# A change to a kernel

A Trainium2 kernel in Tile. Each change is traced through the code before it is run; then its result is given, and at the end why.

## The inputs

From the reference program:

~~~python
D_MODEL = 1024
BATCH = 1
SEQ = 256
DEPTH = 2
CHUNK = 64
N_A = DEPTH // 2
N_B = DEPTH - N_A
D_FF = 2816
GMLP_WIDTH = 4 * D_MODEL
GMLP_HALF = GMLP_WIDTH // 2
GMLP_WINDOW = 128
GMLP_GROUPS = 8
GMLP_GROUP_DIM = GMLP_HALF // GMLP_GROUPS
N_HEADS = 16
HEAD_DIM = D_MODEL // N_HEADS
LEFT_CHUNKS = 8
BAND = (LEFT_CHUNKS + 1) * CHUNK
LEFT_PAD = LEFT_CHUNKS * CHUNK
MAX_REL = 4 * CHUNK
N_REL = (CHUNK - 1) + MAX_REL + 1
ALPHA = (2.0 * DEPTH) ** 0.25
BETA = (8.0 * DEPTH) ** -0.25
LN_EPS = 1e-5
N_MOD = 9
kernel_name = "hybrid_gmlp_yoco_chunk_attention_encoder"
_drawn_inputs = setup_inputs
def setup_inputs(seed: int = 0) -> dict:
    key = jax.random.key(seed)
    ks = jax.random.split(key, 24)
    D = D_MODEL
    f32 = jnp.float32
    nrm = lambda k, shape: jax.random.normal(k, shape, dtype=f32)
    v_scale = jnp.concatenate([jnp.ones((D,), f32), jnp.full((D,), BETA, f32)])
    return {
        "x": nrm(ks[0], (BATCH, SEQ, D)),
        "c": nrm(ks[1], (BATCH, D)),
        "w_ada": nrm(ks[2], (DEPTH, D, N_MOD * D)) * (0.1 * D ** -0.5),
        "b_ada": nrm(ks[3], (DEPTH, N_MOD * D)) * 0.01,
        "ln_g": 1.0 + 0.01 * nrm(ks[4], (DEPTH, 3, D)),
        "ln_b": 0.01 * nrm(ks[5], (DEPTH, 3, D)),
        "ffn_gu": nrm(ks[6], (DEPTH, 2, D, 2 * D_FF)) * D ** -0.5,
        "ffn_down": nrm(ks[7], (DEPTH, 2, D_FF, D)) * (BETA * D_FF ** -0.5),
        "gmlp_w_in": nrm(ks[8], (N_A, D, GMLP_WIDTH)) * D ** -0.5,
        "gmlp_b_in": 0.01 * nrm(ks[9], (N_A, GMLP_WIDTH)),
        "gmlp_ln_g": 1.0 + 0.01 * nrm(ks[10], (N_A, GMLP_HALF)),
        "gmlp_ln_b": 0.01 * nrm(ks[11], (N_A, GMLP_HALF)),
        "gmlp_w_s": nrm(ks[12], (N_A, GMLP_GROUPS, GMLP_WINDOW, GMLP_WINDOW)) * (0.5 * GMLP_WINDOW ** -0.5),
        "gmlp_b_s": 1.0 + 0.01 * nrm(ks[13], (N_A, GMLP_GROUPS, GMLP_WINDOW)),
        "gmlp_w_out": nrm(ks[14], (N_A, GMLP_HALF, D)) * (BETA * GMLP_HALF ** -0.5),
        "w_ada_kv": nrm(ks[15], (D, 2 * D)) * (0.1 * D ** -0.5),
        "b_ada_kv": 0.01 * nrm(ks[16], (2 * D,)),
        "w_kv": nrm(ks[17], (D, 2 * D)) * D ** -0.5 * v_scale[None, :],
        "attn_w_q": nrm(ks[18], (N_B, D, D)) * D ** -0.5,
        "attn_rel_bias": 0.5 * nrm(ks[19], (N_B, N_HEADS, N_REL)),
        "attn_w_o": nrm(ks[20], (N_B, D, D)) * (BETA * D ** -0.5),
    }
def setup_inputs(seed=0):
    import zlib
    import numpy as np
    out = dict(_drawn_inputs(seed))
    spreads = {}
    factors = {'b_ada': 8.0,
     'gmlp_b_in': 8.0,
     'gmlp_ln_g': 64.0,
     'gmlp_ln_b': 64.0,
     'gmlp_b_s': 54.774,
     'w_ada_kv': 5.077,
     'b_ada_kv': 27.216,
     'attn_rel_bias': 4.599}
    for name, (base, spread) in spreads.items():
        noise = np.random.default_rng([zlib.crc32(name.encode()), seed]).standard_normal(out[name].shape)
        drawn = base * np.exp(spread * noise) if base else spread * noise
        out[name] = __import__('jax').numpy.asarray(drawn.astype(out[name].dtype))
    for name, factor in factors.items():
        out[name] = (out[name] * factor).astype(out[name].dtype)
    return out
~~~

## The kernel

This version passes the check below.

~~~python
from contextlib import ExitStack
import concourse.bass as bass
import concourse.tile as tile
from concourse import mybir
from concourse.masks import make_identity
from concourse._compat import with_exitstack
F32 = mybir.dt.float32
F32R = mybir.dt.float32r
AF = mybir.ActivationFunctionType
ALU = mybir.AluOpType
AX = mybir.AxisListType
P = 128
D = 1024
SEQ = 256
NT = SEQ // P
KD = D // P
D_FF = 2816
GH = 2048
NG = 8
NH = 16
HD = 64
CH = 64
NREL = 320
RELW = 384
ALPHA = 4.0 ** 0.25
EPS = 1e-5
NEG = -1.0e30
HALVES = (0, 512, 1024)
ENDS = [HALVES, (0, 512, 768, 1024)]
N_RAW = 6
N_UNIT = 11
N_BIG = 18
LAG_A = 3
LAG_H = (4.5, 5)
LAG_H2 = 2
LAG_R = ((18, 22), (18, 22))
LAG_S = 1
LAG_HL = 2
LAG_K = 8
LAG_W = 8
LAG_T = 1.5
LAG_V = ((5, 8, 28, 32), (5, 9, 30, 36))
AHEAD = 6
AHEAD_H = 8
LAG_G = 8
N_WARM = (6, 28)
COLS = [(0, 1), (0, 0), (0, 4), (0, 3), (0, 7), (0, 6), (1, 1), (1, 0), ("kv", 1), ("kv", 0),
        (1, 4), (1, 3), (1, 7), (1, 6)]
N_MODS = len(COLS)
COLS += [(l, m) for l in range(2) for m in (2, 5, 8)]
SUMS = [(0, 2), (0, 4), (0, 3), (0, 5), (0, 7), (0, 6), (0, 8), (1, 1), (1, 0), ("kv", 1), ("kv", 0),
        (1, 2), (1, 4), (1, 3), (1, 5), (1, 7), (1, 6), (1, 8)]
@with_exitstack
def encoder_kernel(ctx, tc, a, out):
    nc = tc.nc
    ET = mybir.EngineType
    PSUM = bass.MemoryType.PSUM
    pool = lambda name, bufs, **kw: ctx.enter_context(tc.tile_pool(name=name, bufs=bufs, **kw))
    const = pool("const", 1)
    rawp = pool("rawp", N_RAW)
    unitp = pool("unitp", N_UNIT)
    htp = pool("htp", 8)
    bigp = pool("bigp", N_BIG)
    xp = pool("xp", 1)
    rowp = pool("rowp", 1)
    gatep = pool("gatep", 2)
    dramp = pool("dramp", 2, space=bass.MemoryType.DRAM)
    sgp = pool("sgp", 5)
    ap_ = pool("ap", 4)
    bcp = pool("bcp", 2)
    smp = pool("smp", 4)
    modp = pool("modp", 6)
    ps = pool("ps", 6, space=PSUM)
    pt = pool("pt", 2, space=PSUM)
    uid = [0]
    def nm(s):
        uid[0] += 1
        return f"{s}_{uid[0]}"
    c_row = const.tile([P, D], F32, name="c_row")
    c_raw = const.tile([P, KD], F32, name="c_raw")
    nc.sync.dma_start(out=c_raw, in_=a["c"].rearrange("o (p j) -> (o p) j", j=KD))
    X = [xp.tile([P, D], F32, name=f"X{t}") for t in range(NT)]
    c_act = const.tile([P, KD], F32, name="c_act")
    bcol = const.tile([P, len(COLS), KD], F32, name="bcol")
    ident = const.tile([P, P], F32, name="ident")
    make_identity(nc, ident)
    nc.scalar.activation(c_act, c_raw, AF.Silu)
    mhalf = const.tile([P, 1], F32, name="mhalf")
    nc.vector.memset(mhalf, -0.5)
    lncols = const.tile([P, 2, 6, KD], F32, name="lncols")
    bs_sb = const.tile([P, NG], F32, name="bs_sb")
    wsT = const.tile([P, NG, P], F32, name="wsT")
    def load_first():
        nc.sync.dma_start(out=bcol, in_=a["b_cols"])
        for sl in (slice(0, N_MODS, 2), slice(N_MODS, None)):
            nc.gpsimd.tensor_scalar(bcol[:, sl], bcol[:, sl], 1.0, None, op0=ALU.add)
    def load_x(t):
        nc.sync.dma_start(out=X[t], in_=a["x"][t * P:(t + 1) * P, :])
    def load_small():
        nc.sync.dma_start(out=lncols, in_=a["lncols"])
        nc.sync.dma_start(out=bs_sb, in_=a["b_sT"])
        nc.sync.dma_start(out=wsT, in_=a["w_sT"])
        nc.gpsimd.memset(wsT[CH:P, :, 0:CH], 0.0)
    def load_raw(srcs, p=None, tag="raw"):
        raw = (p or rawp).tile([P, D], F32, tag=tag, name=nm("raw"))
        for view, src in srcs(raw):
            nc.sync.dma_start(out=view, in_=src)
        count["loads"] += 1
        return raw
    def load_col(ci, j):
        return load_raw(lambda raw: [(raw, a["w_cols"][ci, j * P:(j + 1) * P, :])])
    def column(ci, j, m, raw):
        nc.vector.tensor_tensor_reduce(out=raw, in0=raw, in1=c_row, scale=1.0,
                                       scalar=bcol[:, ci, j:j + 1], op0=ALU.mult, op1=ALU.add,
                                       accum_out=m[:, j:j + 1])
    mods = {}
    count = {"loads": 0}
    vec = {}
    def sum_step(key, j):
        ci = COLS.index(key)
        if j == 0:
            vec[key] = modp.tile([P, KD], F32, tag="mod", name=nm("mod"))
        column(ci, j, vec[key], load_col(ci, j))
        if j == KD - 1:
            if ci < N_MODS:
                mods[key] = vec[key]
            else:
                finish_gate(key, vec[key])
    gates = []
    def finish_gate(key, m):
        if key[1] != 5:
            nc.vector.tensor_scalar(m, m, 0.5, None, op0=ALU.mult)
        row = dramp.tile([1, D], F32, tag="grow", name=nm("grow"))
        nc.gpsimd.dma_start(out=row.rearrange("o (p j) -> (o p) j", j=KD), in_=m)
        def load():
            g = gatep.tile([P, D], F32, tag="gate", name=nm("gate"))
            nc.sync.dma_start(out=g, in_=row.partition_broadcast(P))
            mods[key] = g
        gates.append((count["loads"] + LAG_G, load))
    def load_gates(all_=False):
        while gates and (all_ or count["loads"] >= gates[0][0]):
            gates.pop(0)[1]()
    sums = [(key, j) for key in SUMS for j in range(KD)]
    ada = {"rate": [(0.0, 0.0)], "credit": 0.0}
    def pump(n, quiet):
        left, rate = ada["rate"][0]
        if not quiet:
            ada["credit"] = min(ada["credit"] + n * rate, 2.0)
        if len(ada["rate"]) > 1:
            ada["rate"][0] = (left - n, rate)
            if left - n <= 0:
                ada["rate"].pop(0)
    def run_sums(full):
        if sums and ada["credit"] >= (2.0 if full else 1.0):
            ada["credit"] -= 1.0
            sum_step(*sums.pop(0))
    def need(*keys):
        while any(k in [k_ for k_, _ in sums] for k in keys):
            sum_step(*sums.pop(0))
    stream = []
    part_ = {}
    ready = {}
    now = {"hi": 0, "lo": 0, "freed": 0, "ahead": 0, "first": 0, "n": 1, "ticks": 1.0, "at": 0.0,
           "next": 0}
    def prep_hi():
        n = now["hi"]
        raw = load_raw(stream[n])
        hi = unitp.tile([P, D], F32R, tag="hi", name=nm("hi"))
        nc.scalar.copy(hi, raw)
        part_[n] = raw, hi
        now["hi"] += 1
    def prep_lo():
        n = now["lo"]
        if n == now["hi"]:
            prep_hi()
        raw, hi = part_.pop(n)
        lo = unitp.tile([P, D], F32R, tag="lo", name=nm("lo"))
        nc.vector.tensor_tensor(lo, raw, hi.bitcast(F32), op=ALU.subtract)
        ready[n] = hi, lo
        now["lo"] += 1
    def prep(to, soon=0):
        free = min(now["freed"] + N_UNIT, len(stream))
        done_ = now["lo"]
        while now["lo"] < min(soon if now["lo"] > done_ else max(int(to), soon), free):
            prep_lo()
        while now["hi"] < min(now["lo"] + 1, free):
            prep_hi()
        return now["lo"] > done_
    def get(n):
        while now["lo"] <= n:
            prep_lo()
        return ready[n]
    def begin(n, ahead=AHEAD):
        now.update(ahead=ahead, first=now["next"], n=n, ticks=NT * n, at=0.0, next=now["next"] + n)
        return range(now["first"], now["next"])
    def row_units(w, k0, nk, c0=0):
        return [lambda raw, k=k: [(raw, w[k * P:(k + 1) * P, c0:c0 + D])]
                for k in range(k0, k0 + nk)]
    def gu_units(w, c0, wd):
        wv = w.rearrange("k (s f) -> k s f", s=2)
        if wd == 512:
            return [lambda raw, k=k: [(raw.rearrange("p (s n) -> p s n", s=2),
                                       wv[k * P:(k + 1) * P, :, c0:c0 + 512])] for k in range(KD)]
        def two(raw, k):
            rv = raw.rearrange("p (q s n) -> p q s n", q=2, s=2)
            return [(rv[:, q], wv[(k + q) * P:(k + q + 1) * P, :, c0:c0 + 256]) for q in range(2)]
        return [lambda raw, k=k: two(raw, k) for k in range(0, KD, 2)]
    def new_accs(nb):
        return [ps.tile([P, 512], F32, tag="ps", name=nm("acc")) for _ in range(nb)]
    def mm_unit(accs, xs, w, ui, nk, k0=0, ns=None, cuts=HALVES):
        wh, wl = w
        nb = len(accs)
        per = 2 if nb == 1 else 1
        for q in range(per):
            k = k0 + ui * per + q
            xh, xl = xs[k]
            cols = [(accs[s][:, :cuts[q + s + 1] - cuts[q + s]], slice(cuts[q + s], cuts[q + s + 1]))
                    for s in (range(nb) if ns is None else ns)]
            for acc, sl in cols:
                nc.tensor.matmul(acc, lhsT=xh, rhs=wh[:, sl], start=k == 0, stop=False)
                nc.tensor.matmul(acc, lhsT=xh, rhs=wl[:, sl], start=False, stop=False)
            for acc, sl in cols:
                nc.tensor.matmul(acc, lhsT=xl, rhs=wh[:, sl], start=False, stop=k == nk - 1)
    late = []
    def after(n, fn, early=False):
        late.append([n, fn, early])
    def flush():
        while late:
            late.pop(0)[1]()
    def tick(n, soon=0, quiet=False, split=True):
        for e in late:
            e[0] -= n
        due = [e for e in late if e[0] <= 0]
        for e in sorted(due, key=lambda e: not e[2]):
            late.remove(e)
            e[1]()
        now["at"] += n
        full = split and prep(now["first"] + now["ahead"] + now["n"] * now["at"] / now["ticks"], soon)
        pump(n, quiet)
        if not quiet:
            run_sums(full)
        load_gates()
    def gemm_pass(t, xs, units, nk, nb=2, accs=None, k0=0, cuts=HALVES, half=None):
        accs = accs or new_accs(nb)
        for ns in ([[s] for s in range(nb)] if half else [None]):
            share = (cuts[ns[0] + 1] - cuts[ns[0]]) / D if ns else 1
            for i, n in enumerate(units):
                mm_unit(accs, xs, get(n), i, nk, k0, ns, cuts)
                if t == NT - 1 and (not ns or ns[0] == nb - 1):
                    now["freed"] = n + 1
                tick(share, n + 3 if t == 0 else 0, half is not None,
                     half is None or t == 0 or (i % 2 == 1 and i < 6))
            if half:
                half(ns[0], accs[ns[0]])
        return accs
    def split4(src, tiles, then, lag=LAG_S):
        hi, lo = tiles
        nc.scalar.copy(hi, src)
        def second():
            nc.vector.tensor_tensor(lo, src, hi.bitcast(F32), op=ALU.subtract)
            then()
        after(lag, second, True)
    def tiles4(hi, lo, n):
        return [(hi[:, q * P:(q + 1) * P], lo[:, q * P:(q + 1) * P]) for q in range(n)]
    def transpose_split(src, n, p, tag, store):
        tp = pt.tile([P, 512], F32, tag="pt", name=nm("tp"))
        for q in range(n):
            nc.tensor.transpose(tp[:, q * P:(q + 1) * P], src[:, q * P:(q + 1) * P], ident)
        hi = p.tile([P, 512], F32R, tag=tag, name=nm("th"))
        lo = p.tile([P, 512], F32R, tag=tag, name=nm("tl"))
        split4(tp[:, :n * P], (hi[:, :n * P], lo[:, :n * P]),
               lambda: store.extend(tiles4(hi, lo, n)))
    def modulated(tp, A, B, js, p, tag, store, lag):
        w = len(js) * P
        hf = sgp.tile([P, 512], F32, tag="sg", name=nm("hf"))
        for i, j in enumerate(js):
            sl = slice(i * P, (i + 1) * P)
            nc.scalar.activation(hf[:, sl], tp[:, sl], AF.Identity,
                                 bias=B[:, j:j + 1], scale=A[:, j:j + 1])
        hi = p.tile([P, 512], F32R, tag=tag, name=nm("hh"))
        lo = p.tile([P, 512], F32R, tag=tag, name=nm("hl"))
        split4(hf[:, :w], (hi[:, :w], lo[:, :w]),
               lambda: store.extend(tiles4(hi, lo, len(js))), lag)
    def make_h(t, half, mods_):
        js = range(half * 4, half * 4 + 4)
        tp = pt.tile([P, 512], F32, tag="pt", name=nm("hp"))
        for i, j in enumerate(js):
            nc.tensor.transpose(tp[:, i * P:(i + 1) * P], X[t][:, j * P:(j + 1) * P], ident)
        (A, B, p, tag, store), *others = mods_
        modulated(tp, A, B, js, p, tag, store[t], LAG_HL)
        if others:
            xs = bigp.tile([P, 512], F32, tag="b", name=nm("xs"))
            nc.scalar.copy(xs, tp)
        for A, B, p, tag, store in others:
            after(LAG_K, lambda A=A, B=B, p=p, tag=tag, store=store:
                  modulated(xs, A, B, js, p, tag, store[t], LAG_S))
    def affine(scl, shift, ln):
        A = modp.tile([P, KD], F32, tag="A", name=nm("A"))
        B = modp.tile([P, KD], F32, tag="B", name=nm("B"))
        g, b = lncols[:, 0, ln, :], lncols[:, 1, ln, :]
        nc.vector.tensor_tensor(A, scl, g, op=ALU.mult)
        nc.vector.tensor_tensor(B, scl, b, op=ALU.mult)
        nc.vector.tensor_tensor(B, B, shift, op=ALU.add)
        return A, B
    def add_y(t, n, acc, gate, first, cuts):
        if gate not in mods:
            need(gate)
            load_gates(True)
        if waiting[t]:
            flush()
        sl = slice(cuts[n], cuts[n + 1])
        w = sl.stop - sl.start
        tmp = sgp.tile([P, w], F32, tag="sg", name=nm("gy"))
        nc.vector.tensor_tensor(tmp, acc[:, :w], mods[gate][:, sl], op=ALU.mult)
        if first:
            nc.vector.scalar_tensor_tensor(X[t][:, sl], X[t][:, sl], ALPHA, tmp,
                                           op0=ALU.mult, op1=ALU.add)
        else:
            nc.vector.tensor_tensor(X[t][:, sl], X[t][:, sl], tmp, op=ALU.add)
    def pieces(x_, cuts):
        return [x_[:, c0:c1] for c0, c1 in zip(cuts, cuts[1:])]
    class Stats:
        def __init__(self, n):
            self.n = 0
            self.st = smp.tile([P, n, 6], F32, tag=f"st{n}", name=nm("st"))
        def add(self, x_):
            nc.vector.bn_stats(out=self.st[:, self.n, :], in_=x_)
            self.n += 1
        def rstd(self):
            mv = smp.tile([P, 2], F32, tag="mv", name=nm("mv"))
            nc.vector.bn_aggr(out=mv, in_=self.st)
            rs = smp.tile([P, 2], F32, tag="rs", name=nm("rs"))
            nc.vector.tensor_scalar(rs[:, 0:1], mv[:, 1:2], EPS, None, op0=ALU.add)
            nc.gpsimd.tensor_tensor(rs[:, 1:2], rs[:, 0:1], mhalf, op=ALU.pow)
            return mv[:, 0:1], rs[:, 1:2]
    lnrow = {}
    def load_lnrow(ln):
        g = rowp.tile([P, D], F32, tag="lng", name=nm("lng"))
        b = rowp.tile([P, D], F32, tag="lnb", name=nm("lnb"))
        nc.sync.dma_start(out=g, in_=a["ln_g"][ln:ln + 1, :].partition_broadcast(P))
        nc.sync.dma_start(out=b, in_=a["ln_b"][ln:ln + 1, :].partition_broadcast(P))
        lnrow[ln] = (g, b)
    waiting = [[], []]
    def residual_affine(t, ln):
        def part(sl):
            g, b = lnrow[ln]
            nc.vector.tensor_tensor(X[t][:, sl], X[t][:, sl], g[:, sl], op=ALU.mult)
            nc.vector.tensor_tensor(X[t][:, sl], X[t][:, sl], b[:, sl], op=ALU.add)
            waiting[t].remove(sl)
        waiting[t] = [slice(i * 512, (i + 1) * 512) for i in range(2)]
        for lag, sl in zip(LAG_R[t], waiting[t]):
            after(lag, lambda sl=sl: part(sl))
    hT = [[], []]
    hkT = [[], []]
    def end_sublayer(t, stats, ln, nxt):
        mu, rs = stats.rstd()
        for x_ in pieces(X[t], HALVES):
            nc.vector.tensor_scalar(x_, x_, mu, rs, op0=ALU.subtract, op1=ALU.mult)
        hT[t] = []
        after(LAG_H[t], lambda: make_h(t, 0, nxt["mods"]))
        def second():
            make_h(t, 1, nxt["mods"])
            residual_affine(t, ln)
            if t == 0:
                after(LAG_W, lambda: load_lnrow(ln))
        after(LAG_H[t] + LAG_H2, second)
    def last_y(t, gate, first, done, cuts=HALVES):
        stats = Stats(len(cuts) - 1)
        def half(n, acc):
            add_y(t, n, acc, gate, first, cuts)
            stats.add(X[t][:, cuts[n]:cuts[n + 1]])
            if n == len(cuts) - 2:
                done(t, stats)
        return half
    def gu_out(t, accs, wd, aT, lag=LAG_A):
        g, u = accs if wd == 512 else (accs[0][:, :wd], accs[0][:, wd:])
        sg = sgp.tile([P, 512], F32, tag="sg", name=nm("sg"))
        nc.scalar.activation(sg[:, :wd], g, AF.Silu)
        def second():
            av = ap_.tile([P, 512], F32, tag="a", name=nm("a"))
            nc.vector.tensor_tensor(av[:, :wd], u, sg[:, :wd], op=ALU.mult)
            after(lag, lambda: transpose_split(av, wd // P, bigp, "b", aT[t]))
        after(LAG_S, second)
    def gu_part(part, aT):
        for c0, wd in part:
            units = begin(KD if wd == 512 else KD // 2)
            for t in range(NT):
                accs = gemm_pass(t, Later(hT, t), units, KD, nb=wd // 256)
                gu_out(t, accs, wd, aT)
    def first_gu_part(w_gu, part, aT):
        units = [gu_units(w_gu, c0, wd) for c0, wd in part]
        warm = pt.tile([P, 512], F32, tag="pt", name=nm("warm"))
        for i in range(N_WARM[0]):
            nc.tensor.transpose(warm[:, i % 4 * P:(i % 4 + 1) * P], ident, ident)
        for n, copy in enumerate((nc.scalar.copy, nc.vector.tensor_copy)):
            warm = pt.tile([P, 512], F32, tag="pt", name=nm("cps"))
            for q in range(4):
                cj = c_act[:, n * 4 + q:n * 4 + q + 1]
                nc.tensor.transpose(warm[:, q * P:(q + 1) * P], cj.to_broadcast([P, P]), ident)
            copy(c_row[:, n * 512:(n + 1) * 512], warm)
        warm = pt.tile([P, 512], F32, tag="pt", name=nm("warm"))
        for i in range(N_WARM[1]):
            nc.tensor.transpose(warm[:, i % 4 * P:(i % 4 + 1) * P], ident, ident)
        accs = [[new_accs(2) for _ in range(NT)], [new_accs(2)]]
        accs[1].append([pt.tile([P, 512], F32, tag="pt", name=nm("acc")) for _ in range(2)])
        sc, sh = (modp.tile([P, KD], F32, tag="mod", name=nm("mod")) for _ in range(2))
        xT = [rowp.tile([P, D], F32, tag=tag, name=nm("xT")) for tag in ("lng", "lnb")]
        cur = {}
        def tiles(k):
            if k % 2 == 0:
                cur["hf"] = sgp.tile([P, 512], F32, tag="sg", name=nm("hf"))
                cur["hi"] = htp.tile([P, 512], F32R, tag="h", name=nm("hh"))
                cur["lo"] = htp.tile([P, 512], F32R, tag="h", name=nm("hl"))
            sl = slice(k % 2 * SEQ, (k % 2 + 1) * SEQ)
            for t in range(NT):
                s_ = slice(sl.start + t * P, sl.start + (t + 1) * P)
                hT[t].append((cur["hi"][:, s_], cur["lo"][:, s_]))
            return cur["hf"][:, sl], (cur["hi"][:, sl], cur["lo"][:, sl])
        def matmuls(gi, k, w):
            wh, wl = w
            pairs = [(hT[t][k], acc, slice(n * 512, (n + 1) * 512))
                     for t in range(NT) for n, acc in enumerate(accs[gi][t])]
            for (xh, _), acc, sl in pairs:
                nc.tensor.matmul(acc, lhsT=xh, rhs=wh[:, sl], start=k == 0, stop=False)
            for (_, xl), acc, sl in pairs:
                nc.tensor.matmul(acc, lhsT=xl, rhs=wh[:, sl], start=False, stop=False)
            for (xh, _), acc, sl in pairs:
                nc.tensor.matmul(acc, lhsT=xh, rhs=wl[:, sl], start=False, stop=k == KD - 1)
        def halves(srcs):
            raw = load_raw(srcs)
            hi = unitp.tile([P, D], F32R, tag="hi", name=nm("hi"))
            lo = unitp.tile([P, D], F32R, tag="lo", name=nm("lo"))
            nc.scalar.copy(hi, raw)
            def second():
                nc.vector.tensor_tensor(lo, raw, hi.bitcast(F32), op=ALU.subtract)
                return hi, lo
            return second
        def load_x(k, n):
            part = slice(k % 4 * SEQ, (k % 4 + n) * SEQ)
            nc.sync.dma_start(out=xT[k // 4][:, part], in_=a["xT"][:, k // 4, part])
        def modulate(k):
            hf, (hi, lo) = tiles(k)
            nc.scalar.activation(hf, xT[k // 4][:, k % 4 * SEQ:(k % 4 + 1) * SEQ], AF.Identity,
                                 bias=sh[:, k:k + 1], scale=sc[:, k:k + 1])
            nc.scalar.copy(hi, hf)
            return hf, lambda: nc.vector.tensor_tensor(lo, hf, hi.bitcast(F32), op=ALU.subtract)
        raws = [load_col(ci, 0) for ci in range(2)]
        load_first()
        load_x(0, 1)
        raw = load_raw(units[0][0], gatep, "gate")
        for ci, m in enumerate((sc, sh)):
            column(ci, 0, m, raws[ci])
        hf, split_h = modulate(0)
        split_h()
        for t in range(NT):
            for n, acc in enumerate(accs[0][t]):
                nc.tensor.matmul(acc, lhsT=hf[:, t * P:(t + 1) * P], rhs=raw[:, n * 512:(n + 1) * 512],
                                 start=True, stop=False)
        second = halves(units[1][0])
        for k in range(1, KD):
            raws = [load_col(ci, k) for ci in range(2)]
            if k == 1 or k % 2 == 0:
                load_x(k, 1 if k == 1 else 2)
            matmuls(1, k - 1, second())
            first = halves(units[0][k])
            for ci, m in enumerate((sc, sh)):
                column(ci, k, m, raws[ci])
            hf, split_h = modulate(k)
            w = first()
            split_h()
            matmuls(0, k, w)
            second = halves(units[1][k])
        w = second()
        prep(1)
        for t in range(NT):
            gu_out(t, accs[0][t], 512, aT, 5 + t)
        matmuls(1, KD - 1, w)
        tick(2, 3)
        for t in range(NT):
            gu_out(t, accs[1][t], 512, aT, 5 + t)
    class Later:
        def __init__(self, store, t):
            self.store, self.t = store, t
        def __getitem__(self, k):
            if k >= len(self.store[self.t]):
                flush()
            return self.store[self.t][k]
    def down_chunks(nk):
        cut = [0, *range(nk % KD or KD, nk + 1, KD)]
        return list(zip(cut, cut[1:]))
    def down(nk, aT, gate, first, done=None, before_last=None, cuts=(HALVES, HALVES)):
        accs = [None] * NT
        for k0, k1 in down_chunks(nk):
            last = k1 == nk
            units = begin(k1 - k0, AHEAD_H if last and done else AHEAD)
            if last and before_last:
                before_last()
            for t in range(NT):
                half = last_y(t, gate, first, done, cuts[t]) if last and done else None
                accs[t] = gemm_pass(t, Later(aT, t), units, nk, len(cuts[t]) - 1, accs[t], k0,
                                    cuts[t], half)
                if last and not done:
                    for n in range(len(cuts[t]) - 1):
                        add_y(t, n, accs[t][n], gate, first, cuts[t])
    def ffn(l, i, gate, done, before_last, parts, start=None, cuts=(HALVES, HALVES)):
        for pi, part in enumerate(parts):
            aT = [[], []]
            if start and pi == 0:
                first_gu_part(a["ffn_gu"][l, i], part[:2], aT)
                start()
                gu_part(part[2:], aT)
            else:
                gu_part(part, aT)
            last = pi == len(parts) - 1
            down(sum(w for _, w in part) // P, aT, gate, pi == 0,
                 done if last else None, before_last if last else None,
                 cuts if last else (HALVES, HALVES))
    def ffn_stream(l, i, parts, skip=0):
        for pi, part in enumerate(parts):
            for c0, wd in part[skip if pi == 0 else 0:]:
                stream.extend(gu_units(a["ffn_gu"][l, i], c0, wd))
            stream.extend(row_units(a["ffn_down"][l, i], part[0][0] // P,
                                    sum(w for _, w in part) // P))
    PARTS1 = [[(c, 512) for c in (0, 512, 1024)], [(1536, 512), (2048, 512), (2560, 256)]]
    PARTS2 = [[(0, 512), (512, 512)], [(1024, 512), (1536, 256)], [(1792, 512), (2304, 512)]]
    def gmlp_stream():
        for c0 in (GH, GH + D):
            stream.extend(row_units(a["w_in"], 0, KD, c0))
        for ui in range(2):
            stream.extend(row_units(a["w_in"], 0, KD, ui * D))
            stream.extend(row_units(a["w_out"], ui * KD, KD))
    def gmlp(gate, done, before_last):
        V = [[bigp.tile([P, 512], F32, tag="b", name=nm("V")) for _ in range(4)] for _ in range(NT)]
        stats = [Stats(4) for _ in range(NT)]
        def bias_tiles(c0):
            bts = []
            for n in range(2):
                bt = bcp.tile([P, 512], F32, tag="bc", name=nm("bin"))
                nc.scalar.dma_start(
                    out=bt, in_=a["b_in"][:, c0 + n * 512:c0 + (n + 1) * 512].partition_broadcast(P))
                bts.append(bt)
            return bts
        vrow = []
        def load_vrow(n):
            gb = []
            for src in ("v_g", "v_b"):
                x_ = bigp.tile([P, 512], F32, tag="b", name=nm(src))
                nc.sync.dma_start(out=x_, in_=a[src][:, n * 512:(n + 1) * 512].partition_broadcast(P))
                gb.append(x_)
            vrow.append(gb)
        def v_norm(t):
            mu, rs = stats[t].rstd()
            def part(n):
                v, (g, b) = V[t][n], vrow[n]
                nc.vector.scalar_tensor_tensor(v, v, mu, g, op0=ALU.subtract, op1=ALU.mult)
                nc.vector.scalar_tensor_tensor(v, v, rs, b, op0=ALU.mult, op1=ALU.add)
            for n in range(4):
                after(LAG_V[t][n], lambda n=n: part(n))
        for vi in range(2):
            units = begin(KD)
            bts = bias_tiles(GH + vi * D)
            if vi == 1:
                for n in range(4):
                    after(4 if n < 2 else 32 + 2 * n, lambda n=n: load_vrow(n))
            for t in range(NT):
                accs = gemm_pass(t, Later(hT, t), units, KD)
                vs = V[t][vi * 2:vi * 2 + 2]
                for n, v in enumerate(vs):
                    nc.vector.tensor_tensor(v, accs[n], bts[n], op=ALU.add)
                    nc.scalar.activation(v, v, AF.Gelu)
                def second(t=t, vs=vs, vi=vi):
                    for v in vs:
                        stats[t].add(v)
                    if vi == 1:
                        v_norm(t)
                after(LAG_S, second)
        def spatial(t, us, ui, aT):
            sps = []
            for n in range(2):
                sp = pt.tile([P, 512], F32, tag="pt", name=nm("sp"))
                for q in range(2):
                    g = ui * 4 + n * 2 + q
                    sl = slice(q * 256, (q + 1) * 256)
                    nc.tensor.matmul(sp[:, sl], lhsT=wsT[:, g, :], rhs=V[t][ui * 2 + n][:, sl],
                                     start=True, stop=True)
                sps.append(sp)
            def second():
                for n, sp in enumerate(sps):
                    av = ap_.tile([P, 512], F32, tag="a", name=nm("us"))
                    for q in range(2):
                        g = ui * 4 + n * 2 + q
                        sl = slice(q * 256, (q + 1) * 256)
                        nc.vector.scalar_tensor_tensor(av[:, sl], sp[:, sl], bs_sb[:, g:g + 1],
                                                       us[n][:, sl], op0=ALU.add, op1=ALU.mult)
                    after(LAG_A - 1 + n,
                          lambda av=av: transpose_split(av, 4, bigp, "b", aT[t]))
            after(LAG_S, second)
        for ui in range(2):
            units = begin(KD)
            bts = bias_tiles(ui * D)
            aT = [[], []]
            for t in range(NT):
                accs = gemm_pass(t, Later(hT, t), units, KD)
                us = []
                for n in range(2):
                    u = sgp.tile([P, 512], F32, tag="sg", name=nm("u"))
                    nc.vector.tensor_tensor(u, accs[n], bts[n], op=ALU.add)
                    nc.scalar.activation(u, u, AF.Gelu)
                    us.append(u)
                after(LAG_S, lambda t=t, us=us, ui=ui, aT=aT: spatial(t, us, ui, aT))
            down(KD, aT, gate, ui == 0, done if ui == 1 else None,
                 before_last if ui == 1 else None)
    def transposed(accs, scale, name, store):
        def turn(n, s_):
            tp = pt.tile([P, 512], F32, tag="pt", name=nm("tp"))
            for q in range(4):
                nc.tensor.transpose(tp[:, q * P:(q + 1) * P], s_[:, q * P:(q + 1) * P], ident)
            store(n, tp)
        for n in range(2):
            s_ = sgp.tile([P, 512], F32, tag="sg", name=nm(name))
            nc.scalar.mul(s_, accs[n], scale)
            after(LAG_T + n, lambda n=n, s_=s_: turn(n, s_))
    def attention_stream():
        for w, c0 in ((a["w_kv"], 0), (a["w_q"], 0), (a["w_kv"], D), (a["w_o"], 0)):
            stream.extend(row_units(w, 0, KD, c0))
    def attention(gate, done, before_last):
        groups = [[tuple(range(b + p, b + 8, 2)) for b in (0, 8) for p in (0, 1)],
                  [tuple(range(b + p, b + 4, 2)) for b in (0, 4, 8, 12) for p in (0, 1)]]
        order = [(t, hs) for t in range(NT) for hs in groups[t]]
        bias = {}
        def load_bias():
            if len(bias) == len(order):
                return
            t, hs = order[len(bias)]
            nk = P * (t + 1)
            bt = bcp.tile([P, len(hs), nk], F32, tag="bc", name=nm("bias"))
            src = bass.AP(a["rel"].tensor, hs[0] * P * RELW + 2 * P - t * P,
                          [[RELW - 1, P], [2 * P * RELW, len(hs)], [1, nk]])
            nc.scalar.dma_start(out=bt, in_=src)
            nc.gpsimd.memset(bt[0:CH, :, nk - CH:nk], NEG)
            bias[t, hs] = bt
        for _ in range(2):
            load_bias()
        kT = [bigp.tile([P, 2, SEQ], F32, tag="b", name=nm("kT")) for _ in range(4)]
        vv = [None] * NT
        qT = [None] * NT
        units = begin(KD)
        for t in range(NT):
            accs = gemm_pass(t, Later(hkT, t), units, KD)
            def store_k(n, tp, t=t):
                for m in range(2):
                    nc.scalar.copy(kT[n * 2 + m][:, :, t * P:(t + 1) * P],
                                   tp.rearrange("p (q s) -> p q s", q=4)[:, m * 2:m * 2 + 2, :])
            transposed(accs, 1.0, "k", store_k)
        units = begin(KD)
        for t in range(NT):
            accs = gemm_pass(t, Later(hT, t), units, KD)
            qT[t] = [bigp.tile([P, 512], F32, tag="b", name=nm("qT")) for _ in range(2)]
            transposed(accs, HD ** -0.5, "q", lambda n, tp, t=t: nc.scalar.copy(qT[t][n], tp))
        st = {}
        oT = [[], []]
        ob = {}
        def scores(t, hs):
            nk = P * (t + 1)
            nh = len(hs)
            bt = bias[t, hs]
            sc = ps.tile([P, 512], F32, tag="ps", name=nm("sc"))
            pr = sgp.tile([P, nh, nk], F32, tag="sg", name=nm("pr"))
            m = smp.tile([P, 4, nh], F32, tag="m", name=nm("m"))
            for q, h in enumerate(hs):
                b0 = (h % 2) * HD
                hp = h // 2
                nc.tensor.matmul(sc[:, q * nk:(q + 1) * nk],
                                 lhsT=qT[t][hp // 4][b0:b0 + HD, (hp % 4) * P:(hp % 4 + 1) * P],
                                 rhs=kT[hp // 2][b0:b0 + HD, hp % 2, 0:nk], start=True, stop=True)
            for q in range(nh):
                nc.vector.tensor_tensor_reduce(out=pr[:, q, :], in0=sc[:, q * nk:(q + 1) * nk],
                                               in1=bt[:, q, :], scale=1.0, scalar=-3.0e38,
                                               op0=ALU.add, op1=ALU.max, accum_out=m[:, 0, q:q + 1])
            nc.vector.tensor_scalar(m[:, 1, :], m[:, 0, :], -1.0, None, op0=ALU.mult)
            for q in range(nh):
                nc.scalar.activation(pr[:, q, :], pr[:, q, :], AF.Exp, bias=m[:, 1, q:q + 1],
                                     scale=1.0, accum_out=m[:, 2, q:q + 1])
            load_bias()
            def second():
                nc.vector.reciprocal(m[:, 3, :], m[:, 2, :])
                for q in range(nh):
                    nc.vector.tensor_scalar(pr[:, q, :], pr[:, q, :], m[:, 3, q:q + 1], None,
                                            op0=ALU.mult)
                st[(t, hs)] = pr
            after(LAG_T, second)
        def probsT(t, hs):
            pr = st[(t, hs)]
            tp = pt.tile([P, 512], F32, tag="pt", name=nm("pT"))
            nb = t + 1
            for q in range(len(hs)):
                for b in range(nb):
                    i = q * nb + b
                    nc.tensor.transpose(tp[:, i * P:(i + 1) * P], pr[:, q, b * P:(b + 1) * P], ident)
            pT = ap_.tile([P, 512], F32, tag="a", name=nm("pTs"))
            nc.scalar.copy(pT, tp)
            st[(t, hs)] = pT
        def v_proj(t, units):
            accs = gemm_pass(t, Later(hkT, t), units, KD)
            vv[t] = []
            for n in range(2):
                v = bigp.tile([P, 512], F32, tag="b", name=nm("vv"))
                nc.scalar.copy(v, accs[n])
                vv[t].append(v)
        def av(t, hs):
            pT = st.pop((t, hs))
            nb = t + 1
            if hs[0] % 8 == 0:
                ob[t] = ps.tile([P, 512], F32, tag="ps", name=nm("ob"))
            o = ob[t]
            for q, h in enumerate(hs):
                r0 = (h % 2) * HD
                c0 = ((h % 8) // 2) * P
                for b in range(nb):
                    i = q * nb + b
                    nc.tensor.matmul(o[r0:r0 + HD, c0:c0 + P],
                                     lhsT=vv[b][h // 8][:, (h % 8) * HD:(h % 8 + 1) * HD],
                                     rhs=pT[:, i * P:(i + 1) * P], start=b == 0, stop=b == nb - 1)
            if hs[-1] % 8 == 7:
                hi = bigp.tile([P, 512], F32R, tag="b", name=nm("oh"))
                lo = bigp.tile([P, 512], F32R, tag="b", name=nm("ol"))
                split4(o, (hi, lo), lambda: oT[t].extend(tiles4(hi, lo, 4)))
        def later(*steps):
            for lag, f, t, gs in steps:
                for g in gs:
                    after(lag, lambda f=f, t=t, g=g: f(t, g))
        units = begin(KD)
        g0, g1 = groups
        later(*((i + 3, scores, 0, g0[i:i + 1]) for i in range(4)))
        v_proj(0, units)
        for i in range(4):
            later((i + 0.5, probsT, 0, g0[i:i + 1]), (i + 0.5, scores, 1, g1[i:i + 1]))
        later((5, av, 0, g0[:2]), (6, av, 0, g0[2:]))
        v_proj(1, units)
        before_last()
        for i in range(4):
            later((0.7 * i, probsT, 1, g1[i:i + 1]), (0.7 * i, scores, 1, g1[i + 4:i + 5]))
        later((3, av, 1, g1[:2]), (4, av, 1, g1[2:4]), (5, probsT, 1, g1[4:6]),
              (6, av, 1, g1[4:6]), (6.5, probsT, 1, g1[6:]), (7, av, 1, g1[6:]))
        units = begin(KD, AHEAD_H)
        for t in range(NT):
            gemm_pass(t, Later(oT, t), units, KD, half=last_y(t, gate, True, done))
    def next_affine(ln, nxt, *keys):
        def f():
            need(*(k for ks in keys for k in ks))
            nxt["mods"] = [affine(mods[s_], mods[b_], ln) + dst
                           for (s_, b_), dst in zip(keys, ((htp, "h", hT), (bigp, "b", hkT)))]
        return f
    def step(ln, *rate):
        ada["rate"] = list(rate)
        nxt = {}
        return lambda t, stats: end_sublayer(t, stats, ln, nxt), nxt
    def final(t, stats):
        mu, rs = stats.rstd()
        g, b = lnrow[5]
        for c0, c1 in zip(ENDS[t], ENDS[t][1:]):
            x_ = X[t][:, c0:c1]
            nc.vector.scalar_tensor_tensor(x_, x_, mu, g[:, c0:c1], op0=ALU.subtract, op1=ALU.mult)
            nc.vector.scalar_tensor_tensor(x_, x_, rs, b[:, c0:c1], op0=ALU.mult, op1=ALU.add)
            nc.sync.dma_start(out=out[t * P:(t + 1) * P, c0:c1], in_=x_)
    def start():
        for lag, fn in ((12, lambda: load_x(0)), (18, lambda: load_x(1)), (40, load_small)):
            after(lag, fn)
    ffn_stream(0, 0, PARTS1, 2)
    gmlp_stream()
    ffn_stream(0, 1, PARTS1)
    ffn_stream(1, 0, PARTS2)
    attention_stream()
    ffn_stream(1, 1, PARTS1)
    with tc.manual_schedule(engines={ET.SP, ET.PE, ET.DVE, ET.Activation, ET.Pool}):
        done, nxt = step(0, (6, 0), (16, 0.55), (96, 0.43), (0, 0))
        ffn(0, 0, (0, 2), done, next_affine(0, nxt, ((0, 4), (0, 3))), PARTS1, start=start)
        done, nxt = step(1, (22, 0), (10, 0.4), (20, 0), (0, 0.28))
        gmlp((0, 5), done, next_affine(1, nxt, ((0, 7), (0, 6))))
        done, nxt = step(2, (18, 0), (0, 0.42))
        ffn(0, 1, (0, 8), done, next_affine(2, nxt, ((1, 1), (1, 0)), (("kv", 1), ("kv", 0))), PARTS1)
        done, nxt = step(3, (22, 0), (0, 0.33))
        ffn(1, 0, (1, 2), done, next_affine(3, nxt, ((1, 4), (1, 3))), PARTS2)
        done, nxt = step(4, (12, 0), (0, 0.47))
        attention((1, 5), done, next_affine(4, nxt, ((1, 7), (1, 6))))
        step(5, (18, 0), (0, 0.3))
        ffn(1, 1, (1, 8), final, lambda: load_lnrow(5), PARTS1, cuts=ENDS)
def kernel(x, c, w_ada, b_ada, ln_g, ln_b, ffn_gu, ffn_down, gmlp_w_in, gmlp_b_in, gmlp_ln_g,
           gmlp_ln_b, gmlp_w_s, gmlp_b_s, gmlp_w_out, w_ada_kv, b_ada_kv, w_kv, attn_w_q,
           attn_rel_bias, attn_w_o):
    import numpy as np
    import concourse.bacc as bacc
    from concourse.bass_utils import run_bass_kernel_spmd
    n = lambda v: np.asarray(v)
    cols = lambda v: n(v).reshape(6, KD, P).transpose(2, 0, 1)
    rel = np.zeros((NH, P, RELW), np.float32)
    rel[:, :, :NREL] = n(attn_rel_bias)[0][:, None, ::-1]
    w_of = lambda l, m: (n(w_ada_kv) if l == "kv" else n(w_ada)[l])[:, m * D:(m + 1) * D]
    b_of = lambda l, m: (n(b_ada_kv).reshape(-1) if l == "kv" else n(b_ada)[l])[m * D:(m + 1) * D]
    feat = lambda i: np.arange(D) if i < N_MODS else np.arange(D).reshape(P, KD).T.reshape(-1)
    by_p = np.arange(D).reshape(P, KD).T.reshape(-1)
    arrays = {
        "x": n(x)[0], "c": n(c).reshape(1, D),
        "xT": n(x)[0].T.reshape(2, KD // 2, P, SEQ).transpose(2, 0, 1, 3).reshape(P, 2, D),
        "w_cols": np.stack([w_of(*k)[by_p].T[feat(i)] for i, k in enumerate(COLS)]),
        "b_cols": np.stack([b_of(*k)[feat(i)].reshape(KD, P) for i, k in enumerate(COLS)])
                  .transpose(2, 0, 1),
        "ln_g": n(ln_g).reshape(6, D), "ln_b": n(ln_b).reshape(6, D),
        "lncols": np.stack([cols(ln_g), cols(ln_b)], axis=1),
        "ffn_gu": n(ffn_gu), "ffn_down": n(ffn_down),
        "w_in": n(gmlp_w_in)[0], "b_in": n(gmlp_b_in), "v_g": n(gmlp_ln_g), "v_b": n(gmlp_ln_b),
        "w_sT": n(gmlp_w_s)[0].transpose(2, 0, 1), "b_sT": n(gmlp_b_s)[0].T,
        "w_out": n(gmlp_w_out)[0],
        "w_kv": n(w_kv), "w_q": n(attn_w_q)[0], "rel": rel, "w_o": n(attn_w_o)[0],
    }
    arrays = {k: np.ascontiguousarray(v) for k, v in arrays.items()}
    nc = bacc.Bacc("TRN2", target_bir_lowering=False, num_devices=1, dynamic_dma_scratch_size=1024)
    aps = {k: nc.dram_tensor(k, v.shape, mybir.dt.from_np(v.dtype), kind="ExternalInput").ap()
           for k, v in arrays.items()}
    out = nc.dram_tensor("out", (SEQ, D), F32, kind="ExternalOutput").ap()
    with tile.TileContext(nc) as tc:
        encoder_kernel(tc, aps, out)
    r = run_bass_kernel_spmd(nc, [arrays], core_ids=[0])
    return r.results[0]["out"].reshape(1, SEQ, D)
~~~

## The check

Each version is built for the chip and then run in the instruction-level simulator with its race detector on. The run must end, and the outputs must be finite and agree with the reference within bounds. A version can fail by a data race, a semaphore race, a deadlock, NaN or inf, wrong values, a read of memory that it has not written, or a refusal by the build. The simulator fills memory that was never written with NaN and refuses most reads of bytes that still belong to an earlier tile. Tile gives a tile its slot at its first write; tiles of one tag take their slots in the order in which the code first writes them, while other ready work may be reordered; a deadlock over slots is found when the kernel is built.

## Change 1, to the kernel above

~~~diff
--- before.py
+++ after.py
@@ -96,8 +96,9 @@
             nc.gpsimd.tensor_scalar(bcol[:, sl], bcol[:, sl], 1.0, None, op0=ALU.add)
     def load_x(t):
         nc.sync.dma_start(out=X[t], in_=a["x"][t * P:(t + 1) * P, :])
+    def load_lncols():
+        nc.sync.dma_start(out=lncols, in_=a["lncols"])
     def load_small():
-        nc.sync.dma_start(out=lncols, in_=a["lncols"])
         nc.sync.dma_start(out=bs_sb, in_=a["b_sT"])
         nc.sync.dma_start(out=wsT, in_=a["w_sT"])
         nc.gpsimd.memset(wsT[CH:P, :, 0:CH], 0.0)
@@ -652,11 +653,6 @@
                     nc.scalar.copy(kT[n * 2 + m][:, :, t * P:(t + 1) * P],
                                    tp.rearrange("p (q s) -> p q s", q=4)[:, m * 2:m * 2 + 2, :])
             transposed(accs, 1.0, "k", store_k)
-        units = begin(KD)
-        for t in range(NT):
-            accs = gemm_pass(t, Later(hT, t), units, KD)
-            qT[t] = [bigp.tile([P, 512], F32, tag="b", name=nm("qT")) for _ in range(2)]
-            transposed(accs, HD ** -0.5, "q", lambda n, tp, t=t: nc.scalar.copy(qT[t][n], tp))
         st = {}
         oT = [[], []]
         ob = {}
@@ -729,19 +725,28 @@
             for lag, f, t, gs in steps:
                 for g in gs:
                     after(lag, lambda f=f, t=t, g=g: f(t, g))
+        g0, g1 = groups
+        def each(f, t, gs, *lags):
+            later(*((lag, f, t, [g]) for lag, g in zip(lags, gs)))
         units = begin(KD)
-        g0, g1 = groups
-        later(*((i + 3, scores, 0, g0[i:i + 1]) for i in range(4)))
+        for t in range(NT):
+            if t == 1:
+                each(scores, 0, g0, 4, 5.5, 7)
+            accs = gemm_pass(t, Later(hT, t), units, KD)
+            qT[t] = [bigp.tile([P, 512], F32, tag="b", name=nm("qT")) for _ in range(2)]
+            transposed(accs, HD ** -0.5, "q", lambda n, tp, t=t: nc.scalar.copy(qT[t][n], tp))
+        units = begin(KD)
+        each(probsT, 0, g0, 1, 2.5, 3.5, 5)
+        each(scores, 0, g0[3:], 1.7)
+        each(scores, 1, g1, 4, 5, 6, 7)
         v_proj(0, units)
-        for i in range(4):
-            later((i + 0.5, probsT, 0, g0[i:i + 1]), (i + 0.5, scores, 1, g1[i:i + 1]))
-        later((5, av, 0, g0[:2]), (6, av, 0, g0[2:]))
+        each(av, 0, g0, 1, 1, 2, 2)
+        each(probsT, 1, g1, 2.5, 3.5, 5, 6.5)
+        each(scores, 1, g1[4:], 3, 4.5, 6, 7.5)
         v_proj(1, units)
         before_last()
-        for i in range(4):
-            later((0.7 * i, probsT, 1, g1[i:i + 1]), (0.7 * i, scores, 1, g1[i + 4:i + 5]))
-        later((3, av, 1, g1[:2]), (4, av, 1, g1[2:4]), (5, probsT, 1, g1[4:6]),
-              (6, av, 1, g1[4:6]), (6.5, probsT, 1, g1[6:]), (7, av, 1, g1[6:]))
+        each(av, 1, g1, 1, 1, 2, 2, 4, 4, 6, 6)
+        each(probsT, 1, g1[4:], 2.5, 3, 4.5, 5)
         units = begin(KD, AHEAD_H)
         for t in range(NT):
             gemm_pass(t, Later(oT, t), units, KD, half=last_y(t, gate, True, done))
@@ -764,7 +769,7 @@
             nc.vector.scalar_tensor_tensor(x_, x_, rs, b[:, c0:c1], op0=ALU.mult, op1=ALU.add)
             nc.sync.dma_start(out=out[t * P:(t + 1) * P, c0:c1], in_=x_)
     def start():
-        for lag, fn in ((12, lambda: load_x(0)), (18, lambda: load_x(1)), (40, load_small)):
+        for lag, fn in ((12, lambda: load_x(0)), (18, lambda: load_x(1)), (40, load_lncols), (104, load_small)):
             after(lag, fn)
     ffn_stream(0, 0, PARTS1, 2)
     gmlp_stream()
@@ -775,11 +780,11 @@
     with tc.manual_schedule(engines={ET.SP, ET.PE, ET.DVE, ET.Activation, ET.Pool}):
         done, nxt = step(0, (6, 0), (16, 0.55), (96, 0.43), (0, 0))
         ffn(0, 0, (0, 2), done, next_affine(0, nxt, ((0, 4), (0, 3))), PARTS1, start=start)
-        done, nxt = step(1, (22, 0), (10, 0.4), (20, 0), (0, 0.28))
+        done, nxt = step(1, (22, 0), (10, 0.4), (20, 0), (0, 0.31))
         gmlp((0, 5), done, next_affine(1, nxt, ((0, 7), (0, 6))))
         done, nxt = step(2, (18, 0), (0, 0.42))
         ffn(0, 1, (0, 8), done, next_affine(2, nxt, ((1, 1), (1, 0)), (("kv", 1), ("kv", 0))), PARTS1)
-        done, nxt = step(3, (22, 0), (0, 0.33))
+        done, nxt = step(3, (20, 0), (0, 0.36))
         ffn(1, 0, (1, 2), done, next_affine(3, nxt, ((1, 4), (1, 3))), PARTS2)
         done, nxt = step(4, (12, 0), (0, 0.47))
         attention((1, 5), done, next_affine(4, nxt, ((1, 7), (1, 6))))
~~~

### Trace

1. The hunks, in order.
 - `load_small` splits: the `lncols` DMA moves into `load_lncols`. `bs_sb`, `wsT` and the Pool memset stay in `load_small`.
 - The q projection leaves its place before `st = {}`. It touches `qT` (bigp "b"), sgp "sg", pt and ps.
 - `each` is added, q is re-inserted with t=0 scores inside its t=1 pass, and all attention lags change. This touches "sg" (5), "a" (4), "bc" (2), "m" (4), "b" (18), ps (6) and pt (2).
 - `start`: `load_lncols` at 40 and `load_small` at 104.
 - `step(1)`'s last rate goes 0.28 to 0.31, and `step(3)` goes (22,0),(0,0.33) to (20,0),(0,0.36). These touch the "mod" (6), "gate" (2), "grow" (2) and "raw" tags.

2. Are `wsT` and `bs_sb` loaded before `spatial`? Ticks after `start()` in ffn(0,0): gu 16, down of 12 k-tiles 8+16, gu 16+16+8, down of 10 k-tiles 4+16 (halved shares). The sum is 100. `load_small` thus falls 4 ticks into gmlp, or earlier on a flush. `spatial` first runs after two v passes pairs (32 ticks), one u pass (8) and `after(LAG_S, ...)`, near tick 141. The writes precede the reads in code, and Tile orders the memset behind the DMA. Closed.

3. Is `lncols` written before `affine`? `before_last()` of ffn(0,0) runs at tick 16+24+40+4 = 84, and `load_lncols` at 40. The destination is a const tile with its own tag, so SP waits for no slot. Closed.

4. Do the faster rates run "mod" out of slots? `sc` and `sh` take the first two allocations, and with six slots key i of SUMS has a free one once the keys up to i-6 are read. It is enough for key 7 that (0,4) is read at `affine` 0, for key 10 that (0,7) is read in gmlp, and for key 13 that (1,1) is read in ffn(0,1).
 - ffn(0,0) gives about 8.8 + 64*0.43 = 36 steps.
 - gmlp has 80 non-quiet ticks: 4 + 28*0.31 = 12.7, total about 49. The start of key 6 is at step 48; key 7 is at 56.
 - ffn(0,1): 98*0.42 = 41, total about 90. Key 10 starts at 80, after gmlp's affine; key 13 starts at 104, not reached.
 - ffn(1,0): 96*0.36 = 34.6, total about 125. Key 13 starts at 104, after ffn(0,1)'s affine. For key 15 at 120 it is enough that ("kv",1) is read, and it already is.
 Closed with margins of several steps.

5. Can a gate load come before its slot's last reader? With two slots, (0,8) needs (0,2) finished; it completes at step 56, in ffn(0,1). (1,2) completes at 96, in ffn(1,0), and needs (0,5), finished in gmlp. (1,5) completes at 120, still in ffn(1,0), and needs (0,8), finished. (1,8) completes at 144, past ffn(1,0), and needs (1,2). "grow" rows are read after `LAG_G` 8 loads, while gate keys are at least 24 sum loads apart. Closed.

6. Does the weight stream still match? `attention_stream` is k, q, v, o; the `begin(KD)` calls still run k, q, v, o. The names `st`, `scores`, `later`, `g0`, `g1`, `each` are defined before use. `each` zips lags with groups, so three lags take `g0[:3]` and `g0[3:]` takes the fourth.

7. Attention timeline, with zero at the start of q's t=1 pass; lags round up to whole ticks. The q t=0 turns run at 2 and 3. Scores A, B, C run at 4, 6, 7; their `second` at 6, 8, 9. At 8 q t=1 ends: turns at 10 and 11. probsT A..D at 9, 11, 12, 13; scores D at 10, its `second` at 12. Every probsT follows its `st[(t, hs)] = pr`: A 9>6, B 11>8, C 12>9, D 13>12. Scores t=1 a..d at 12 to 15, after `qT[1]` is complete at 11, `second` at 14 to 17.

8. From 16, with `vv[0]` set: av(0) at 17, 17, 18, 18. probsT a..d at 19, 20, 21, 23. Scores e..h at 19, 21, 22, 24, `second` at 21, 23, 24 and 25.5. From 24 the share is 0.5: av a,b 25; c,d 26; e,f 28; g,h 30. probsT e 26.5, f 27, g 28.5, h 29. Each av follows its probsT, and those of t=1 follow `vv[1]`. No KeyError, and no stale tile.

9. Does "bc" order hold? Scores run A, B, C, D, a..h, the exact `order`; each call loads the bias two ahead after its own reads of `bt` are emitted. Two slots suffice.

10. "sg", five slots: the tightest point is time 8, when pr A, B, C are live and `transposed` writes two `s_` tiles: 3+2 = 5, equal to the bufs. At 10, `turn(0)` was registered before the D scores and comes first in `late`: B, C, s1, D = 4. At 11 it falls to C, D. At 15 a..d = 4; at 19 probsT a precedes scores e in list order, giving 4. At 22 d..g = 4; at 24 e..h = 4. At 28 `add_y` adds a temporary to g, h. It never exceeds five. Closed.

11. "a", four slots: A..D fill it from 13 to 17; all four av calls finish at 18, before a at 19. a..d fill it at 23 and are released at 25 and 26, before e at 26.5. At 28 e and f go, before g at 28.5. Closed. "m" lives two ticks, so at most three are live.

12. "b": in q, `hkT` 8 + kT 4 + qT 4 = 16; vv[0] arrives when `hkT[0]` has been read. At 18: hkT[1] 4 + kT 4 + qT[1] 2 + vv[0] 2 + oT[0] 4 = 16 of 18, since D at 10 was the last reader of qT[0]. vv[1] fits too. Closed.

13. PSUM: pass accs 2, `sc` 1, `ob` 1, plus the next accs, stays within 6. In `av` each head's b=0 and b=1 matmuls are adjacent. The Trainium skill's PSUM page says a `first_mm` matmul clears bits but not data over bank × quadrants, so finished columns survive. `sc` groups keep one head parity, hence one row tile per bank.

14. Readiness of oT: oT[0] gets its last tiles at 19, and the o pass starts at 24. The last av of t=1 is at 30, its split at 31, and the t=1 pass begins at 32. `waiting[0]` and `waiting[1]` from ffn(1,0) clear near 21 and 29 ticks into attention, before `add_y`, so even a flush is not needed.

15. Weighing: no fault was met. The riskiest new access is the pair of `s_` writes at the end of q t=1 with three `pr` live; it closes on `sgp = pool("sgp", 5)`, with probsT A following without needing a sixth slot. The forecast is a pass, the remaining doubt being fractional-lag or credit arithmetic done by hand.

Verdict before the run: it passes the check (chance of passing: 93 in 100).

### Result

The version passed the check.

## Why change 1 passed

A near version read memory that it had not written, or went out of bounds:

~~~text
RuntimeError: Attempt to read data for sbuf tensor wsT_119 (id: 16) accessed memory that's uninitialized
~~~

From that version to this one:

~~~diff
--- before.py
+++ after.py
@@ -770,5 +770,5 @@
             nc.sync.dma_start(out=out[t * P:(t + 1) * P, c0:c1], in_=x_)
     def start():
-        for lag, fn in ((12, lambda: load_x(0)), (18, lambda: load_x(1)), (40, load_lncols), (150, load_small)):
+        for lag, fn in ((12, lambda: load_x(0)), (18, lambda: load_x(1)), (40, load_lncols), (104, load_small)):
             after(lag, fn)
     ffn_stream(0, 0, PARTS1, 2)
@@ -781,9 +781,9 @@
         done, nxt = step(0, (6, 0), (16, 0.55), (96, 0.43), (0, 0))
         ffn(0, 0, (0, 2), done, next_affine(0, nxt, ((0, 4), (0, 3))), PARTS1, start=start)
-        done, nxt = step(1, (22, 0), (10, 0.4), (20, 0), (0, 0.28))
+        done, nxt = step(1, (22, 0), (10, 0.4), (20, 0), (0, 0.31))
         gmlp((0, 5), done, next_affine(1, nxt, ((0, 7), (0, 6))))
         done, nxt = step(2, (18, 0), (0, 0.42))
         ffn(0, 1, (0, 8), done, next_affine(2, nxt, ((1, 1), (1, 0)), (("kv", 1), ("kv", 0))), PARTS1)
-        done, nxt = step(3, (22, 0), (0, 0.33))
+        done, nxt = step(3, (20, 0), (0, 0.36))
         ffn(1, 0, (1, 2), done, next_affine(3, nxt, ((1, 4), (1, 3))), PARTS2)
         done, nxt = step(4, (12, 0), (0, 0.47))
~~~

The result turns on emission order: Tile orders a read only behind writes the code has already issued. The risky place is `load_small`, which writes `bs_sb` and `wsT` and was moved from lag 40 to lag 104. Ticks counted from `start()` in the first `ffn` are 16 + 24 + 40 + 20 = 100. The two v rounds of `gmlp` add 32 and the first u pass 8. `after(LAG_S, lambda t=t, us=us, ui=ui, aT=aT: spatial(...))` therefore fires at tick 141, and its matmul takes `lhsT=wsT[:, g, :]`. With `(104, load_small)` the DMA and the memset of `wsT` are emitted 37 ticks earlier, so Tile orders them before that read.

The near version had `(150, load_small)`, nine ticks after the first `spatial`. Its message names `wsT_119` as uninitialized, which matches that matmul. The message names the tensor but no instruction, so the exact read is likely rather than shown. Its rates 0.28, (22, 0) and 0.33 also differ, but they only set when modulation sums run and do not touch `wsT`. The deciding rule comes from the code and the message.

`lncols` stays at lag 40, ahead of its first read in `affine` at tick 84. What a chip would do with lag 150 is not run.

The trace in hindsight. The forecast was right. Step 2 decided it: 100 ticks to the end of the first `ffn`, the load at 104, the read at 141. The recount gives the same numbers, and the near version's lag of 150 falls on the other side of 141. Recounted, step 4 holds (the rates give about 36, 49, 90 and 125 sums at the four boundaries), and so does step 10 (five live "sg" tiles at time 8). Step 15 names the "sg" writes as riskiest, while the near run shows the `wsT` load as the place where a neighbouring value broke. The pass settles its doubt about fractional lags and credits for the simulator only. No step rested on left-out lines.

To carry over. When a load is deferred by a tick count, sum the ticks from its registration to the first emitted read of each tensor it writes, and check that the lag is smaller.
